# A change to a kernel

A Trainium2 kernel in raw Bass. Each change is traced through the code before it is run; then its result is given, and at the end why.

## The inputs

From the reference program:

~~~python
D_MODEL = 1024
BATCH = 1
SEQ = 1024
DEPTH = 1
DEC_BATCH = 8
DEC_SEQ = 4
PAST_LEN = 8192
PAGE_SIZE = 128
H_A = 4
DV_A = D_MODEL // H_A
DK_A = DV_A // 2
QK_A = H_A * DK_A
CONV_W = 4
H_B = 4
DV_B = D_MODEL // H_B
DK_B = DV_B // 2
QK_B = H_B * DK_B
GLA_RANK = 16
GLA_TAU = 16.0
CHUNK = 64
D_FF = ((8 * D_MODEL // 3 + 255) // 256) * 256
EPS = 1e-6
SPLIT_SIZES = (2 * QK_A, H_A * DV_A, H_A * DV_A, H_A, H_A,
               QK_B, QK_B, H_B * DV_B, H_B * DV_B, GLA_RANK,
               D_MODEL, D_MODEL)
N_IN = 2 * QK_A + 2 * H_A * DV_A + 2 * H_A + 2 * QK_B + 2 * H_B * DV_B + GLA_RANK + 2 * D_MODEL
kernel_name = "hybrid_mlstm_gla_adaln_step"
_drawn_inputs = setup_inputs
def setup_inputs(seed: int = 0) -> dict:
    key = jax.random.key(seed)
    ks = jax.random.split(key, 32)
    nrm = jax.random.normal
    D = D_MODEL
    inp = {}
    inp["x_prompt"] = nrm(ks[0], (BATCH, SEQ, D), jnp.float32)
    inp["x_sample"] = nrm(ks[1], (DEC_BATCH, DEC_SEQ, D), jnp.float32)
    inp["state_conv"] = nrm(ks[2], (DEPTH, DEC_BATCH, CONV_W - 1, 2 * QK_A), jnp.float32)
    inp["state_C"] = 0.1 * nrm(ks[3], (DEPTH, DEC_BATCH, H_A, DK_A, DV_A), jnp.float32)
    inp["state_n"] = nrm(ks[4], (DEPTH, DEC_BATCH, H_A, DK_A), jnp.float32)
    inp["state_m"] = 0.5 * nrm(ks[5], (DEPTH, DEC_BATCH, H_A), jnp.float32)
    inp["state_S"] = (DK_B ** -0.5) * nrm(ks[6], (DEPTH, DEC_BATCH, H_B, DK_B, DV_B), jnp.float32)
    inp["c_prompt"] = nrm(ks[7], (BATCH, D), jnp.float32)
    inp["c_sample"] = nrm(ks[8], (DEC_BATCH, D), jnp.float32)
    inp["g_norm1"] = 1.0 + 0.05 * nrm(ks[9], (DEPTH, D), jnp.float32)
    inp["g_norm2"] = 1.0 + 0.05 * nrm(ks[10], (DEPTH, D), jnp.float32)
    inp["w_ada"] = 0.5 * D ** -0.5 * nrm(ks[11], (DEPTH, D, 6 * D), jnp.float32)
    inp["b_ada"] = 0.02 * nrm(ks[12], (DEPTH, 6 * D), jnp.float32)
    inp["w_in"] = D ** -0.5 * nrm(ks[13], (DEPTH, D, N_IN), jnp.float32)
    inp["conv_w"] = 0.5 * nrm(ks[14], (DEPTH, CONV_W, 2 * QK_A), jnp.float32)
    inp["conv_b"] = 0.02 * nrm(ks[15], (DEPTH, 2 * QK_A), jnp.float32)
    inp["b_igate"] = 0.1 * nrm(ks[16], (DEPTH, H_A), jnp.float32)
    inp["b_fgate"] = jnp.linspace(3.0, 6.0, H_A, dtype=jnp.float32)[None, :] + 0.1 * nrm(ks[17], (DEPTH, H_A), jnp.float32)
    inp["g_head_a"] = 1.0 + 0.05 * nrm(ks[18], (DEPTH, H_A, DV_A), jnp.float32)
    inp["w_alpha"] = GLA_RANK ** -0.5 * nrm(ks[19], (DEPTH, GLA_RANK, QK_B), jnp.float32)
    inp["b_alpha"] = 2.0 + 0.1 * nrm(ks[20], (DEPTH, QK_B), jnp.float32)
    inp["g_head_b"] = 1.0 + 0.05 * nrm(ks[21], (DEPTH, H_B, DV_B), jnp.float32)
    inp["w_out"] = D ** -0.5 * nrm(ks[22], (DEPTH, D, D), jnp.float32)
    inp["w_ffn_gate"] = D ** -0.5 * nrm(ks[23], (DEPTH, D, D_FF), jnp.float32)
    inp["w_ffn_up"] = D ** -0.5 * nrm(ks[24], (DEPTH, D, D_FF), jnp.float32)
    inp["w_ffn_down"] = D_FF ** -0.5 * nrm(ks[25], (DEPTH, D_FF, D), jnp.float32)
    inp["g_final"] = 1.0 + 0.05 * nrm(ks[26], (D,), jnp.float32)
    return inp
def setup_inputs(seed=0):
    import zlib
    import numpy as np
    out = dict(_drawn_inputs(seed))
    spreads = {}
    factors = {'g_head_a': 7.318, 'g_head_b': 5.242, 'g_norm2': 3.851}
    for name, (base, spread) in spreads.items():
        noise = np.random.default_rng([zlib.crc32(name.encode()), seed]).standard_normal(out[name].shape)
        drawn = base * np.exp(spread * noise) if base else spread * noise
        out[name] = __import__('jax').numpy.asarray(drawn.astype(out[name].dtype))
    for name, factor in factors.items():
        out[name] = (out[name] * factor).astype(out[name].dtype)
    return out
~~~

## The kernel

This version passes the check below. Parts that the changes do not touch are left out, as marked.

~~~python
from contextlib import ExitStack
import concourse.bass as bass
from concourse import mybir
F32 = mybir.dt.float32
F32R = mybir.dt.float32r
BF16 = mybir.dt.bfloat16
U8 = mybir.dt.uint8
ALU = mybir.AluOpType
ACT = mybir.ActivationFunctionType
P = 128
D = 1024
KC = D // P
SEQ = 1024
NSEQ, SLEN = 8, 4
NS = NSEQ * SLEN
T = SEQ + NS
NC = SEQ // P
NT = NC + 1
# ... lines 19 to 24 left out
EPS = 1e-6
# ... lines 26 to 28 left out
NPC = 3
PC = T // NPC
NCOND = 1 + NSEQ
# ... lines 32 to 63 left out
class Steps:
    def __init__(self, engine, sem, per=0):
        self.e, self.sem, self.per, self.base, self.n, self.i = engine, sem, per, None, 0, 0
# ... lines 67 to 73 left out
    def did(self, ins):
        ins.then_inc(self.sem, 1)
        self.n += 1
        return self.n
    def link(self, ins):
        self.did(ins)
        self.e.wait_ge(self.sem, self.value())
def bc(ap, n):
    return ap.to_broadcast(list(ap.shape[:-1]) + [n])
def mid(ap, n):
    return ap.unsqueeze(1).to_broadcast([ap.shape[0], n, ap.shape[1]])
def setup_phase(nc, g, a):
    with ExitStack() as ctx:
        sb = lambda n, s, d=F32: ctx.enter_context(nc.sbuf_tensor(n, s, d))
        sem = lambda n: ctx.enter_context(nc.semaphore(n))
        xs = sb("x_rows", [P, NT, D])
        vr = sb("vec_rows", [P, P])
# ... lines 91 to 120 stand in the diff
            @block.sync
            def _(sp):
                def small(dst, src):
                    sp.dma_start(dst, src).then_inc(s_small, 16)
# ... lines 125 to 131 left out
                small(vr[V_AL:NV, :], a["b_alpha"].rearrange("o (r c) -> (o r) c", c=P))
                small(cr[0:1, :], a["c_prompt"])
                small(cr[1:NCOND, :], a["c_sample"])
# ... lines 135 to 147 stand in the diff
                ge = ALU.is_ge
                def keep(v, base, pattern, chan, fill=0.0, op=ge):
                    st.link(pool.affine_select(out=v, in_=v, compare_op=op, fill=fill, base=base,
# ... lines 151 to 174 left out
                st.link(pool.tensor_copy(lmf[:, NL - 1, :], g.ident[:, :]))
                st.link(pool.tensor_copy(g.lmask[:, :, :], lmf[:, :, :]))
# ... lines 177 to 184 stand in the diff
                                       ALU.subtract).then_inc(s_lo, 1)
# ... lines 186 to 192 stand in the diff
                                 g.ident[0:NCOND, 0:NCOND])
                pe.transpose(SMALLB[:, O_N:O_N + NSEQ * H], nr[:, :], g.ident[0:NSEQ * H, 0:NSEQ * H])
                m = NSEQ * (W4 - 1)
                last = None
                for k in range(KC):
                    if O_S + (k + 1) * m > 512:
                        raise ValueError("the small transposes outgrow their bank")
# ... lines 200 to 215 stand in the diff
                        n = P if t < NC else NS
                        last = pe.transpose(bank(u)[:, (t - 4 * q) * P:(t - 4 * q) * P + n], xs[0:n, t, k * P:(k + 1) * P],
                                            g.ident[0:n, 0:n])
# ... lines 219 to 237 stand in the diff
                dve.memset(ssq[:, :], 1.0).then_inc(s_t, 1)
                dve.wait_ge(s_tr, 1)
                dve.tensor_copy(cT[:, :, :], SMALLB[:, O_C:O_N].rearrange("p (k c) -> p k c", c=NCOND)).then_inc(s_trc, 1)
                st.link(dve.tensor_copy(g.vec[:, 0:NV], SMALLB[:, O_V:O_V + NV]))
                dve.tensor_copy(g.n0T[:, :], SMALLB[:, O_N:O_S])
# ... lines 243 to 264 stand in the diff
                    else:
                        v = tmp[:, u % NTMP, 0:NS].rearrange("p (b r) -> p b r", r=SLEN)
# ... lines 267 to 272 stand in the diff
         "L": ["o0", "g0", "o1", "g1"]}
NS_TILES, NW_TILES = len(TILES["S"]), len(TILES["A"])
COLUMN = {("A", "q"): (C_QB, DK), ("A", "k"): (C_KB, DK), ("A", "v"): (C_VB, DV), ("A", "o"): (C_OA, DV), ("A", "g"): (C_GA, DV),
          ("B", "q"): (C_QA, DK), ("B", "k"): (C_KA, DK), ("B", "v"): (C_VA, DV), ("B", "o"): (C_RB, DV), ("B", "g"): (C_GB, DV)}
# ... lines 277 to 283 stand in the diff
    "B": [("sums", 0)] + [(f"level{l}", 4 + 3 * l) for l in range(NL)] + [("keys", 27), ("masked", 28)]
    + [("conv_q", 6), ("taps_q", 8), ("silu_q", 10), ("vt0", 14), ("conv_k", 18), ("taps_k", 20), ("silu_k", 22), ("vt1", 26), ("gate_r0", 30), ("gate_r1", 42)]
# ... lines 286 to 341 left out
def mixer_phase(nc, g, a, loops=True):
    with ExitStack() as ctx:
        sb = lambda n, s, d=F32: ctx.enter_context(nc.sbuf_tensor(n, s, d))
        sem = lambda n: ctx.enter_context(nc.semaphore(n))
        RAW, SPL = 4, 2
        raw = sb("w_raw", [P, RAW, 4, P])
        Wh = sb("w_hi", [P, SPL, 4, P], F32R)
        Wl = sb("w_lo", [P, SPL, 4, P], F32R)
        Q = [sb("q_a", [P, T]), sb("q_b", [P, T])]
        K = [sb("k_a", [P, T]), sb("k_b", [P, T])]
        V = [sb("v_a", [P, NT, VX]), sb("v_b", [P, NT, VX])]
# ... lines 353 to 355 left out
        G = sb("gate", [P, 2, T])
        TG = sb("gate_t", [P, T])
        AT = sb("scores_t", [P, T])
        QD = sb("q_decayed", [P, T])
        KD = sb("k_decayed", [P, NT * P])
        TA = sb("temp_a", [P, T])
        TB = sb("temp_b", [P, T])
        ST = sb("sample_state", [P, NSEQ, VX])
        SS = sb("state", [P, 2, VX])
        M = sb("mix", [P, 2, T])
        HS = sb("sample_heads", [P, VX])
        QM = sb("q_masked", [P, NSEQ, NS])
        rows = sb("gate_rows", [P, T])
        cols = sb("gate_cols", [P, NT, 3 * H])
# ... lines 370 to 378 left out
        ssq = sb("head_ssq", [P, NT])
# ... lines 380 to 385 left out
        s_hi, s_lo, s_used = sem("w_hi_made"), sem("w_lo_made"), sem("w_used")
# ... lines 387 to 390 left out
        s_small, s_init = sem("small_in"), sem("buffers_set")
        s_dve, s_pool = sem("dve_chain"), sem("pool_chain")
        s_r1, s_r2, s_r3, s_rows = sem("rows_x"), sem("rows_exp"), sem("rows_args"), sem("rows_ready")
# ... lines 394 to 399 left out
        s_ms, s_sq, s_hn = sem("head_ms_ready"), sem("head_sqrt"), sem("heads_normed")
        s_gr, s_gate, s_sum = sem("gate_r"), sem("gate_ready"), sem("mixers_summed")
        s_mst = sem("mix_stored")
        s_x, s_nab, s_ln, s_b = sem("alpha_x"), sem("alpha_nab"), sem("alpha_ln"), sem("b_sums")
# ... lines 404 to 419 left out
        def piece(w, i, l, c):
            per = 3 * 2 * NW_TILES
            if w == "S":
                k, j = 3 * l + c, 0
            else:
                k, j = 3 * (NS_TILES + l + (NW_TILES if isB(w) else 0)) + c, i
            return static(j, per, k, 4)
# ... lines 427 to 447 left out
        RB = lambda n: g.ps[4 + n % NRB]
        free = lambda n: s_free[n % NRB]
        PARTS = [(0, 512), (512, 512), (SEQ, NS)]
# ... lines 451 to 470 left out
        with nc.Block() as block:
# ... lines 472 to 685 left out
            def _(act):
# ... lines 687 to 738 left out
                def window(w, i):
# ... lines 740 to 742 left out
                    for x in TIMELINE[w]:
# ... lines 744 to 753 left out
                        if name == "rows":
                            act.wait_ge(s_r1, 1)
# ... lines 756 to 766 stand in the diff
                            act.activation(Z[:, 0:ZO], CV[:, 0:ZO], ACT.Tanh, scale=0.5).then_inc(s_th, 1)
                        elif name in ("vt0", "vt1"):
                            j = int(name[2])
                            dst = V[0 if w in "SB" else 1]
# ... lines 771 to 805 left out
                        elif name in CHAIN or name == "sample_out":
# ... lines 807 to 809 left out
                            dst = v[:, c, 0:vw] if c < NC else HS[0:NS, 0:vw]
# ... lines 811 to 879 left out
            def _(dve):
# ... lines 881 to 1117 left out
                def rows_stage():
                    I, X, LF, B_, MM = M[0:H, 0, :], M[0:H, 1, :], AT[0:H, :], QD[0:H, :], TA[0:H, :]
# ... lines 1120 to 1152 left out
def ffn_phase(nc, g, a, loops=True):
    with ExitStack() as ctx:
        sb = lambda n, s, d=F32: ctx.enter_context(nc.sbuf_tensor(n, s, d))
        sem = lambda n: ctx.enter_context(nc.semaphore(n))
        RING = 4
        raw = sb("f_raw", [P, RING, 4, P])
        Wh = sb("f_hi", [P, RING, 4, P], F32R)
        Wl = sb("f_lo", [P, RING, 4, P], F32R)
        X = sb("x_t", [P, KC, T])
        NXR = 4
        XR = sb("x_tile", [P, NXR, D])
        SQ = sb("squares", [P, T])
        SQT = sb("square", [P, T])
        TH = sb("ffn_tanh", [P, T])
        SG = sb("ffn_silu", [P, T])
# ... lines 1168 to 1174 stand in the diff
        co = AC[0:KEEP, 0:D]
        stn = sb("n_rows_out", [H * NCOND, P])
        fss = sb("final_small", [P, NT, 4])
        OT, GF = XR, SQT
# ... lines 1179 to 1181 left out
        s_hi, s_lo, s_used = sem("f_hi_made"), sem("f_lo_made"), sem("f_used")
        s_piece = sem("f_pieces_full")
        s_pf = [sem(f"f_bank_free{n}") for n in range(4)]
        s_ml, s_xl = [sem(f"mix_loaded{m}") for m in range(KC)], [sem(f"x_row_loaded{m}") for m in range(NXR)]
# ... lines 1186 to 1196 stand in the diff
        w_out = a["w_out"][0].rearrange("(k p) n -> p k n", p=P)
        w_gate = a["w_ffn_gate"][0].rearrange("(k p) n -> p k n", p=P)
# ... lines 1199 to 1204 left out
        class Place:
# ... lines 1206 to 1212 left out
            def half(self, k):
                per, base = self.halves
                s, turns = static(self.j, per, base + k, RING)
                return s, turns, self.j * per + (base + k)
            def piece(self, k):
                per, base = self.pieces
                return static(self.j, per, base + k, 4)
# ... lines 1220 to 1222 left out
        def out_place(n):
            return Place(0, ["out"] * n, None)
# ... lines 1225 to 1241 left out
        def source(kind, b, k):
            if kind == "out":
                return w_out[:, 4 * k:4 * k + 4, bass.ds(b * P, P)]
            if kind == "proj":
                t, h = k // 2, k % 2
                src = w_gate if t % 2 == 0 else w_up
                return src[:, 4 * h:4 * h + 4, bass.ds(b * (2 * P) + (t // 2) * P, P)]
            n0, f = k // 2, k % 2
            rows = w_down[bass.ds(b * (2 * P) + f * P, P), 512 * n0:512 * n0 + 512]
# ... lines 1251 to 1258 left out
        def wait_full(e, kind, pl, k):
# ... lines 1260 to 1265 left out
            else:
                t, c = k // 3, k % 3
                if c == 2:
                    e.wait_ge(s_used, pl.half(2 * t + 1)[2] + 1)
# ... lines 1270 to 1275 stand in the diff
            @block.sync
            def _(sp):
                def load_x(t):
                    n = P if t < NC else NS
                    src = a["x_prompt"][0, t * P:(t + 1) * P, :] if t < NC else a["x_sample"].rearrange("b t d -> (b t) d")
                    sp.dma_start(XR[0:n, t % NXR, :], src).then_inc(s_xl[t % NXR], 16)
# ... lines 1282 to 1291 left out
                def step(kind, b, par, pl):
# ... lines 1293 to 1300 left out
                    for k in range(HALVES[kind]):
                        if kind == "out" and b == 0:
                            continue
                        s, turns, before = pl.half(k)
                        wait(sp, s_lo, before - (RING - 1))
# ... lines 1306 to 1308 left out
                sp.wait_ge(s_hl, KC)
                sp.dma_start(GF[:, 0:D], gf).then_inc(s_gf, 16)
# ... lines 1311 to 1338 stand in the diff
                                last.then_inc(s_used, 1)
                            elif h == 1:
# ... lines 1341 to 1352 stand in the diff
                            sl = []
                            for f in range(2):
                                s, _, before = pl.half(2 * nh + f)
                                pe.wait_ge(s_lo, before + 1)
                                sl.append(s)
                            for r in range(12):
                                n, c = r // 3, r % 3
                                bnk, turns = pl.piece(12 * nh + r)
# ... lines 1361 to 1367 left out
                                    last.then_inc(s_used, 2)
# ... lines 1369 to 1385 stand in the diff
                        last = pe.transpose(MISC[half_][0:KEEP, k * P:(k + 1) * P], g.pk[:, kk, :], g.ident[:, :])
                pe.transpose(MISC[2][0:H * NCOND, 0:P], g.nout[:, :], g.ident[:, :]).then_inc(s_co, 1)
                pe.wait_ge(s_cc, 2)
                for t in range(NT):
                    pe.wait_ge(s_xl[t % NXR], 16 * (t // NXR + 1))
# ... lines 1391 to 1401 left out
                bnk, turns = lastp.piece(23)
                pe.wait_ge(s_pf[bnk], turns + 1)
# ... lines 1404 to 1414 stand in the diff
                def hi(pl, k):
                    s, turns, before = pl.half(k)
                    act.wait_ge(s_w[s], turns * 16 + 16)
                    wait(act, s_used, before - (RING - 1))
                    act.activation(Wh[:, s], raw[:, s], ACT.Copy).then_inc(s_hi, 1)
                def step(kind, b, par, pl):
# ... lines 1421 to 1426 stand in the diff
                            act.wait_ge(s_h, k + 1)
                            act.activation(g.Hh[:, k, :], (SQT, TH, SG)[k % 3][:, :], ACT.Copy).then_inc(s_hh, 1)
# ... lines 1429 to 1439 left out
                def gate(b, f, pl):
                    for c in range(NPC):
                        wait_full(act, "proj", pl, 6 * f + c)
                        bnk, _ = pl.piece(6 * f + c)
                        c0, w = span(c)
                        act.activation(TH[:, c0:c0 + w], g.ps[bnk][:, 0:w], ACT.Tanh, scale=0.5).then_inc(s_th, 1)
                def up(b, f, par, pl):
                    for c in range(NPC):
                        bnk, turns = pl.piece(6 * f + 3 + c)
                        act.wait_ge(s_pf[bnk], turns + 1)
                        c0, w = span(c)
                        act.activation(Ah[:, par, f, c0:c0 + w], AC[:, c0:c0 + w], ACT.Copy).then_inc(s_ah, 1)
                ahead(hi, out_place(0), 0)
                for m in range(KC):
# ... lines 1454 to 1469 stand in the diff
                    s, _, before = pl.half(k)
                    pool.wait_ge(s_hi, before + 1)
                    wait(pool, s_used, before - (RING - 1))
                    pool.tensor_tensor(Wl[:, s], raw[:, s], Wh[:, s].bitcast(F32), ALU.subtract).then_inc(s_lo, 1)
                def squares(n):
                    bnk, turns = out_place(n).piece(2)
                    pool.wait_ge(s_pf[bnk], turns + 1)
                    if n == 0:
                        pool.tensor_tensor(SQ[:, :], X[:, 0, :], X[:, 0, :], ALU.mult).then_inc(s_sq, 1)
                    else:
                        pool.wait_ge(s_sq, n)
                        st.link(pool.tensor_tensor(SQT[:, :], X[:, n, :], X[:, n, :], ALU.mult))
                        pool.tensor_tensor(SQ[:, :], SQ[:, :], SQT[:, :], ALU.add).then_inc(s_sq, 1)
                def step(kind, b, par, pl):
                    if kind == "out":
                        ahead(lo, pl, 1)
# ... lines 1486 to 1492 stand in the diff
                    elif kind == "proj":
# ... lines 1494 to 1506 left out
                st = Steps(pool, s_pool)
                ahead(lo, out_place(0), 0)
                for m in range(KC):
                    if m % 3 != 1:
                        pool.wait_ge(s_mh, m + 1)
                        pool.tensor_tensor(g.Hl[:, m, :], mixed(m).bitcast(F32), g.Hh[:, m, :].bitcast(F32), ALU.subtract).then_inc(s_mlo, 1)
                run(pool, step)
# ... lines 1514 to 1520 stand in the diff
                            if c == NPC - 1:
# ... lines 1522 to 1527 stand in the diff
                        dve.tensor_scalar(small[:, 0, 0:NC], sums[:, 0:NC, 0], 1.0 / D, EPS, ALU.mult, ALU.add)
                        dve.tensor_scalar(small[0:NS, 0, NC:NT], sums[0:NS, NC:NT, 0], 1.0 / D, EPS, ALU.mult, ALU.add).then_inc(s_ms, 1)
                        link(dve.scalar_tensor_tensor(am[:, :, :], g.ada[:, 4 * KC:5 * KC, :], 1.0,
# ... lines 1531 to 1542 stand in the diff
                                dve.wait_ge(s_hl, k - 2)
# ... lines 1544 to 1551 left out
                    elif kind == "proj":
                        for f in range(2):
                            n = b * 6 + 3 * f
                            for c in range(NPC):
                                c0, w = span(c)
                                bnk, _ = pl.piece(6 * f + c)
# ... lines 1558 to 1560 left out
                            for c in range(NPC):
                                c0, w = span(c)
                                bnk, bt = pl.piece(6 * f + 3 + c)
# ... lines 1564 to 1575 left out
                def add_prompt(kind, pl, k, n, c, vec):
                    wait_full(dve, kind, pl, k)
                    bnk, _ = pl.piece(k)
                    c0, w = span(c)
                    m = min(w, SEQ - c0)
                    dve.scalar_tensor_tensor(X[:, n, c0:c0 + m], g.ps[bnk][:, 0:m], g.ada[:, vec + n, 0:1], X[:, n, c0:c0 + m],
                                             ALU.mult, ALU.add).then_inc(s_pf[bnk], 1)
                def samples(kind, pl, k, n, vec, count):
                    wait_full(dve, kind, pl, k)
                    bnk, _ = pl.piece(k)
                    wait(dve, s_stm, count * 2 - 2)
                    dve.tensor_tensor(seqv(stm[:, :]), seqv(g.ps[bnk][:, PC - NS:PC]), bc(g.ada[:, vec + n, 1:NCOND].unsqueeze(2), SLEN),
# ... lines 1588 to 1593 stand in the diff
                for b in range(2):
                    dve.tensor_copy(co[0:KEEP, 512 * b:512 * b + 512], MISC[b][0:KEEP, :])
                dve.tensor_copy(stn[:, :], MISC[2][0:H * NCOND, 0:P]).then_inc(s_cc, 2)
                for t in range(NT):
                    n = P if t < NC else NS
                    for b in range(2):
                        u = 2 * t + b
                        dve.wait_ge(s_xt, u + 1)
                        dve.tensor_copy(X[:, 4 * b:4 * b + 4, t * P:t * P + n],
                                        MISC[u % 4][:, :].rearrange("p (k t) -> p k t", t=P)[:, :, 0:n]).then_inc(s_xe, 1)
                    if t % 3 == 1:
                        dve.wait_ge(s_mh, t + 1)
                        dve.tensor_tensor(g.Hl[:, t, :], mixed(t).bitcast(F32), g.Hh[:, t, :].bitcast(F32), ALU.subtract).then_inc(s_mlv, 1)
# ... lines 1607 to 1625 stand in the diff
    a = dict(a, **outs)
# ... lines 1627 to 1629 left out
    with ExitStack() as ctx:
        sb = lambda n, s, d=F32: ctx.enter_context(nc.sbuf_tensor(n, s, d))
        g.ps = [ctx.enter_context(nc.psum_tensor(f"bank{n}", [P, 512], F32)) for n in range(8)]
        g.Hh = sb("h_hi", [P, KC, T], F32R)
        g.Hl = sb("h_lo", [P, KC, T], F32R)
        g.ident = sb("identity", [P, P])
        g.ones = sb("ones", [P, P])
# ... lines 1637 to 1643 left out
        g.cT = sb("c_t", [P, KC, NCOND])
# ... lines 1645 to 1648 left out
        g.nout = sb("n_out", [P, H * NCOND])
# ... lines 1650 to 1677 left out
~~~

## The check

Each version is built for the chip and then run in the instruction-level simulator with its race detector on. The run must end, and the outputs must be finite and agree with the reference within bounds. A version can fail by a data race, a semaphore race, a deadlock, NaN or inf, wrong values, a read of memory that it has not written, or a refusal by the build. The simulator fills memory that was never written with NaN and refuses most reads of bytes that still belong to an earlier tile. The race detector takes semaphore waits and drains, with what follows from them, as order. Queue order serves between TensorE's matmuls and transposes, except in the row-tile case below; on another engine it does not order a compute instruction's write after an earlier compute instruction's read, whatever the distance. It also counts as data races, when nothing orders them, two engines on one PSUM bank and 32-partition quadrant, reads included; two matmuls from different row tiles of one tiling mode into one bank and quadrant; and two Pool instructions in which different Q7 cores both read or both write the same 16 partitions, the cores being counted from each operand's start partition. A wait on an engine's compute instruction covers its earlier compute instructions. Most reads of SBUF or PSUM bytes last written under another tensor's name are refused, padding included.

## Change 1, to the kernel above

~~~diff
--- before.py
+++ after.py
@@ -91,30 +91,33 @@
         cr = sb("c_rows", [NCOND, D])
         nr = sb("n_rows", [NSEQ * H, DK])
         sr = sb("sconv_rows", [NSEQ * (W4 - 1), D])
-        NW = 3
-        wa = sb("w_ada_ring", [P, NW, KC, 2 * P])
+        NW, KH, NA = 4, 2, 4
+        wa = sb("w_ada_ring", [P, NW, KC // KH, 512])
+        ar = sb("ada_rows", [NCOND, NA * 512])
         lmf = sb("level_masks_f", [P, NL, P])
         cT = g.cT
         am = sb("norm1_mult", [P, KC, NCOND])
         junk = sb("junk", [P, D])
         ssq = sb("ssq", [P, NT])
         rstd = sb("rstd", [P, NT])
-        NTMP = 3
+        NTMP = 4
         tmp = sb("h_tmp", [P, NTMP, 4 * P])
-        s_small, s_x = sem("small_loaded"), sem("x_loaded")
+        s_small, s_x = sem("small_loaded"), [sem(f"x_loaded{t}") for t in range(NT)]
         s_wa = [sem(f"w_ada_loaded{i}") for i in range(NW)]
         s_const, s_pool = sem("constants"), sem("pool_steps")
         s_tr, s_trc = sem("small_transposed"), sem("small_copied")
-        s_adau, s_ada = sem("w_ada_used"), sem("ada_full")
+        s_adau, s_arow, s_ada = sem("w_ada_used"), sem("ada_rows_copied"), sem("ada_turned")
         s_ssq, s_t, s_sqrt, s_xn = sem("ssq_done"), sem("ms_done"), sem("sqrt_done"), sem("x_normed")
         s_dve = sem("dve_steps")
         s_xt = sem("x_transposed")
-        s_ht, s_hi, s_lo = sem("h_affine"), sem("h_hi"), sem("h_lo")
+        s_ht, s_hi, s_lo, s_lov = sem("h_affine"), sem("h_hi"), sem("h_lo"), sem("h_lo_by_vector")
         units = [(k, q) for q in range(3) for k in range(KC)]
         NB = 4
         bank = lambda u: g.ps[u % NB]
         SMALLB, ADAB = g.ps[4], g.ps[5]
         O_V, O_C, O_N, O_S = 0, P, P + KC * NCOND, P + KC * NCOND + NSEQ * H
+        EARLY = (6, 14)
+        GROUPS = [(0, 4), (4, 8), (8, NT)]
         def cols(q):
             return (q * 4 * P, 4 * P) if q < 2 else (SEQ, NS)
         with nc.Block() as block:
@@ -135,13 +138,17 @@
                 small(nr[:, :], a["state_n"].rearrange("o b h d -> (o b h) d"))
                 small(sr[:, :], a["state_conv"].rearrange("o b j c -> (o b j) c"))
                 wsrc = a["w_ada"][0].rearrange("(k p) n -> p k n", p=P)
-                for n in range(KC):
+                for n in range(NA * KH):
                     if n >= NW:
                         sp.wait_ge(s_adau, n - NW + 1)
-                    sp.dma_start(wa[:, n % NW], wsrc[:, :, n * 2 * P:(n + 1) * 2 * P]).then_inc(s_wa[n % NW], 16)
-                    if n == 1:
-                        sp.dma_start(xs[:, 0:NC, :], a["x_prompt"][0].rearrange("(t p) d -> p t d", p=P)).then_inc(s_x, 16)
-                        sp.dma_start(xs[0:NS, NC, :], a["x_sample"].rearrange("b t d -> (b t) d")).then_inc(s_x, 16)
+                    j, h = n // KH, n % KH
+                    src = wsrc[:, h * KC // KH:(h + 1) * KC // KH, j * 512:(j + 1) * 512]
+                    sp.dma_start(wa[:, n % NW], src).then_inc(s_wa[n % NW], 16)
+                for t in range(NT):
+                    if t < NC:
+                        sp.dma_start(xs[:, t, :], a["x_prompt"][0, t * P:(t + 1) * P, :]).then_inc(s_x[t], 16)
+                    else:
+                        sp.dma_start(xs[0:NS, t, :], a["x_sample"].rearrange("b t d -> (b t) d")).then_inc(s_x[t], 16)
             @block.gpsimd
             def _(pool):
                 st = Steps(pool, s_pool)
@@ -177,8 +184,10 @@
                 st.link(pool.memset(g.reset[:, :], 1.0))
                 st.link(pool.memset(g.reset[:, 0:SEQ].rearrange("p (c t) -> p c t", t=P)[:, :, 0:1], 0.0))
                 st.link(pool.memset(g.reset[:, SEQ:T].rearrange("p (b t) -> p b t", t=SLEN)[:, :, 0:1], 0.0))
-                pool.memset(g.nout[:, :], 0.0).then_inc(s_const, 1)
+                pool.memset(g.nout[:, :], 0.0)
                 for u, (k, q) in enumerate(units):
+                    if u % 2:
+                        continue
                     c0, n = cols(q)
                     pool.wait_ge(s_hi, u + 1)
                     pool.tensor_tensor(g.Hl[:, k, c0:c0 + n], tmp[:, u % NTMP, 0:n], g.Hh[:, k, c0:c0 + n].bitcast(F32),
@@ -186,7 +195,7 @@
             @block.tensor
             def _(pe):
                 pe.wait_ge(s_small, 12 * 16)
-                pe.wait_ge(s_const, 2)
+                pe.wait_ge(s_const, 1)
                 pe.transpose(SMALLB[:, O_V:O_V + NV], vr[0:NV, :], g.ident[0:NV, 0:NV])
                 for k in range(KC):
                     pe.transpose(SMALLB[:, O_C + k * NCOND:O_C + (k + 1) * NCOND], cr[:, k * P:(k + 1) * P],
@@ -200,16 +209,23 @@
                     last = pe.transpose(SMALLB[:, O_S + k * m:O_S + (k + 1) * m], sr[:, k * P:(k + 1) * P], g.ident[0:m, 0:m])
                 last.then_inc(s_tr, 1)
                 pe.wait_ge(s_trc, 1)
-                for n in range(2 * KC):
-                    if n % 2 == 0:
-                        pe.wait_ge(s_wa[(n // 2) % NW], 16 * (n // 2 // NW + 1))
-                    for k in range(KC):
-                        last = pe.matmul(ADAB[:, n * NCOND:(n + 1) * NCOND], wa[:, (n // 2) % NW, k, (n % 2) * P:(n % 2 + 1) * P],
-                                         cT[:, k, :], start=(k == 0), stop=(k == KC - 1))
-                    if n % 2:
-                        last.then_inc(s_adau, 1)
-                pe.wait_ge(s_xn, NT)
+                for n in range(NA * KH):
+                    j, h = n // KH, n % KH
+                    pe.wait_ge(s_wa[n % NW], 16 * (n // NW + 1))
+                    if h == 0 and j >= 2:
+                        pe.wait_ge(s_arow, j - 1)
+                    for k in range(KC // KH):
+                        last = pe.matmul(g.ps[6 + j % 2][0:NCOND, :], cT[:, h * KC // KH + k, :], wa[:, n % NW, k, :],
+                                         start=(h == 0 and k == 0), stop=(h == KH - 1 and k == KC // KH - 1))
+                    last.then_inc(s_adau, 1)
+                for j in range(NA):
+                    pe.wait_ge(s_arow, j + 1)
+                    for n in range(4 * j, 4 * j + 4):
+                        last = pe.transpose(ADAB[:, n * NCOND:(n + 1) * NCOND], ar[:, n * P:(n + 1) * P], g.ident[0:NCOND, 0:NCOND])
+                last.then_inc(s_ada, 1)
                 for u, (k, q) in enumerate(units):
+                    if k == 0:
+                        pe.wait_ge(s_xn, GROUPS[q][1])
                     if u >= NB:
                         pe.wait_ge(s_ht, u - NB + 1)
                     for t in range(4 * q, min(4 * q + 4, NT)):
@@ -219,19 +235,28 @@
                     last.then_inc(s_xt, 1)
             @block.scalar
             def _(act):
-                act.wait_ge(s_x, 32)
                 act.wait_ge(s_t, 1)
-                for t in range(NT):
+                def squares(t):
                     n = P if t < NC else NS
                     if t:
                         act.wait_ge(s_ssq, t)
+                    act.wait_ge(s_x[t], 16)
                     act.activation(junk[0:n, :], xs[0:n, t, :], ACT.Square, accum_out=ssq[0:n, t:t + 1]).then_inc(s_ssq, 1)
-                act.wait_ge(s_t, 2)
-                act.activation(rstd[:, :], ssq[:, :], ACT.Sqrt).then_inc(s_sqrt, 1)
+                def root(q):
+                    t0, t1 = GROUPS[q]
+                    act.wait_ge(s_t, q + 2)
+                    act.activation(rstd[:, t0:t1], ssq[:, t0:t1], ACT.Sqrt).then_inc(s_sqrt, 1)
+                for t in range(*GROUPS[0]):
+                    squares(t)
+                root(0)
                 for u, (k, q) in enumerate(units):
+                    if u in EARLY:
+                        root(EARLY.index(u) + 1)
                     c0, n = cols(q)
                     act.wait_ge(s_ht, u + 1)
                     act.activation(g.Hh[:, k, c0:c0 + n], tmp[:, u % NTMP, 0:n], ACT.Copy).then_inc(s_hi, 1)
+                    if u < NT - 4:
+                        squares(4 + u)
             @block.vector
             def _(dve):
                 st = Steps(dve, s_dve)
@@ -243,22 +268,37 @@
                 m = NSEQ * (W4 - 1)
                 dve.tensor_copy(g.sconvT[:, :, :], SMALLB[:, O_S:O_S + KC * m].rearrange("p (k c) -> p k c", c=m))
                 st.link(dve.tensor_scalar(g.vec[:, V_HA:V_AL], g.vec[:, V_HA:V_AL], 0.25, None, ALU.mult))
-                dve.wait_ge(s_ssq, NT)
-                dve.tensor_scalar(ssq[:, :], ssq[:, :], 1.0 / D, EPS, ALU.mult, ALU.add).then_inc(s_t, 1)
-                dve.wait_ge(s_sqrt, 1)
-                st.link(dve.reciprocal(ssq[:, :], rstd[:, :]))
-                for t in range(NT):
-                    n = P if t < NC else NS
-                    dve.tensor_scalar(xs[0:n, t, :], xs[0:n, t, :], ssq[0:n, t:t + 1], None, ALU.mult).then_inc(s_xn, 1)
-                dve.wait_ge(s_adau, KC)
+                for j in range(NA):
+                    dve.wait_ge(s_adau, KH * (j + 1))
+                    dve.tensor_copy(ar[:, j * 512:(j + 1) * 512], g.ps[6 + j % 2][0:NCOND, :]).then_inc(s_arow, 1)
+                dve.wait_ge(s_ada, 1)
                 st.link(dve.tensor_tensor(g.ada[:, 0:2 * KC, :], ADAB[:, 0:2 * KC * NCOND].rearrange("p (n c) -> p n c", c=NCOND),
                                           bc(g.vec[:, 0:2 * KC].unsqueeze(2), NCOND), ALU.add))
                 st.link(dve.scalar_tensor_tensor(am[:, :, :], g.ada[:, KC:2 * KC, :], 1.0,
                                                  bc(g.vec[:, V_G1:V_G1 + KC].unsqueeze(2), NCOND), ALU.add, ALU.mult))
+                def normed(q):
+                    t0, t1 = GROUPS[q]
+                    dve.wait_ge(s_ssq, t1)
+                    dve.tensor_scalar(ssq[:, t0:t1], ssq[:, t0:t1], 1.0 / D, EPS, ALU.mult, ALU.add).then_inc(s_t, 1)
+                    dve.wait_ge(s_sqrt, q + 1)
+                    st.link(dve.reciprocal(ssq[:, t0:t1], rstd[:, t0:t1]))
+                    for t in range(t0, t1):
+                        n = P if t < NC else NS
+                        dve.tensor_scalar(xs[0:n, t, :], xs[0:n, t, :], ssq[0:n, t:t + 1], None, ALU.mult).then_inc(s_xn, 1)
+                def lower(u):
+                    k, q = units[u]
+                    c0, n = cols(q)
+                    dve.wait_ge(s_hi, u + 1)
+                    dve.tensor_tensor(g.Hl[:, k, c0:c0 + n], tmp[:, u % NTMP, 0:n], g.Hh[:, k, c0:c0 + n].bitcast(F32),
+                                      ALU.subtract).then_inc(s_lov, 1)
                 for u, (k, q) in enumerate(units):
+                    if u == 0:
+                        normed(0)
+                    if u in EARLY:
+                        normed(EARLY.index(u) + 1)
                     dve.wait_ge(s_xt, u + 1)
                     if u >= NTMP:
-                        dve.wait_ge(s_lo, u - NTMP + 1)
+                        dve.wait_ge(s_lov if u % 2 else s_lo, (u - NTMP) // 2 + 1)
                     if q < 2:
                         dve.tensor_scalar(tmp[:, u % NTMP, :], bank(u)[:, :], am[:, k, 0:1], g.ada[:, k, 0:1],
                                           ALU.mult, ALU.add).then_inc(s_ht, 1)
@@ -267,6 +307,9 @@
                         st.link(dve.tensor_tensor(v, bank(u)[:, 0:NS].rearrange("p (b r) -> p b r", r=SLEN),
                                                   bc(am[:, k, 1:NCOND].unsqueeze(2), SLEN), ALU.mult))
                         dve.tensor_tensor(v, v, bc(g.ada[:, k, 1:NCOND].unsqueeze(2), SLEN), ALU.add).then_inc(s_ht, 1)
+                    if u >= 2 and u % 2 == 0:
+                        lower(u - 1)
+                lower(len(units) - 1)
 TILES = {"S": ["small", "q", "v0", "k", "v1"],
          "A": ["q", "v0", "k", "v1", "o0", "g0", "o1", "g1"],
          "B": ["q", "v0", "k", "v1", "o0", "g0", "o1", "g1"],
@@ -277,7 +320,7 @@
 CHAIN = [f"chunk{c}" for c in range(NC)]
 SAMPLE = [f"sample{b}" for b in range(NSEQ)]
 AT_SLOT = {
-    "S": [("rows", 6), ("conv_q", 14), ("taps_q", 14), ("silu_q", 17), ("vt0", 19), ("rows_t", 21), ("conv_k", 24), ("taps_k", 24), ("silu_k", 28), ("vt1", 29)],
+    "S": [("rows", 6), ("rows_exp", 13), ("conv_q", 14), ("taps_q", 14), ("silu_q", 17), ("vt0", 19), ("rows_t", 21), ("conv_k", 24), ("taps_k", 24), ("silu_k", 28), ("vt1", 29)],
     "A": [("select", 0), ("decay", 1), ("scores", 4), ("interq", 6), ("keys", 8), ("masked", 9), ("vt0", 14), ("vt1", 26)]
     + [(s, 11 + 2 * n) for n, s in enumerate(CHAIN)] + [("sample_out", 28)] + [(s, 29 + n) for n, s in enumerate(SAMPLE)]
     + [("gate0", 37), ("alpha", 38), ("norm", 39), ("turn0", 44), ("gate1", 47), ("turn1", 47)],
@@ -756,11 +799,13 @@
                             act.activation(TB[0:H, :], TB[0:H, :], ACT.Exp).then_inc(s_r2, 1)
                             act.wait_ge(s_r2, 1)
                             act.activation(TB[0:H, :], TB[0:H, :], ACT.Ln, bias=1.0).then_inc(s_r2, 1)
+                        elif name == "rows_exp":
                             act.wait_ge(s_r3, 1)
                             act.activation(rows[32:32 + H, :], TB[0:H, :], ACT.Exp)
                             act.activation(G[32:32 + H, 0, :], VS[0:H, :], ACT.Exp)
                             act.activation(wcr[:, :], me[:, 3, :], ACT.Exp)
                             act.activation(G[64:64 + H, 0, :], TA[0:H, :], ACT.Exp, scale=-1.0).then_inc(s_rows, 1)
+                            act.wait_ge(s_rows, 1)
                         elif name in ("silu_q", "silu_k"):
                             m = (0 if w == "S" else i * 2 + 2) + (2 if name[-1] == "k" else 1)
                             act.wait_ge(s_cv, m)
@@ -1168,7 +1213,6 @@
         AC = sb("ffn_act", [P, T])
         Ah = sb("act_hi", [P, 2, 2, T], F32R)
         Al = sb("act_lo", [P, 2, 2, T], F32R)
-        RD = sb("rstd_rows", [P, P])
         small = sb("norm_small", [P, 4, NT])
         am = sb("norm2_mult", [P, KC, NCOND])
         stm = sb("sample_temp", [P, NS])
@@ -1186,11 +1230,12 @@
         s_mh, s_mlo, s_mlv = sem("mix_hi"), sem("mix_lo"), sem("mix_lo_by_vector")
         s_xt, s_xe = sem("x_turned"), sem("x_taken")
         s_sq, s_sum, s_ms, s_rt, s_rd, s_rb = sem("squares_summed"), sem("norm2_sums"), sem("norm2_ms"), sem("norm2_sqrt"), sem("norm2_rows"), sem("norm2_bcast")
+        s_sql, s_row, s_rowc = sem("last_squares"), sem("norm2_row"), sem("norm2_row_copied")
         s_h, s_hh, s_hl = sem("h2_ready"), sem("h2_hi"), sem("h2_lo")
         s_th, s_ah, s_al = sem("tanh_ready"), sem("act_hi_made"), sem("act_lo_made")
         s_co, s_cc, s_out = sem("states_turned"), sem("states_copied"), sem("stored")
         s_gf = sem("final_gain")
-        s_y = [sem("y_stored0"), sem("y_stored1")]
+        s_y = [sem(f"y_stored{m}") for m in range(NXR)]
         s_stm = sem("samples_gated")
         s_ft, s_fs, s_fm, s_fr, s_fo = sem("final_turned"), sem("final_ssq"), sem("final_ms"), sem("final_sqrt"), sem("final_rows")
         s_dve, s_pool = sem("f_dve_chain"), sem("f_pool_chain")
@@ -1270,6 +1315,8 @@
                 else:
                     e.wait_ge(s_piece, pl.full(2 * t + c) + 1)
         MISC = g.ps[4:8]
+        ENDB = g.ps[4:8] + g.ps[0:4]
+        NE = len(ENDB) // 2
         PARTS = [(0, 512), (512, 512), (SEQ, NS)]
         seqv = lambda v: v.rearrange("p (b t) -> p b t", t=SLEN)
         with nc.Block() as block:
@@ -1311,28 +1358,30 @@
                 for t in range(NT):
                     sp.wait_ge(s_fo, t + 1)
                     if t < NC:
-                        sp.dma_start(a["y_prompt"][0, t * P:(t + 1) * P, :], OT[:, t % 2, 0:D]).then_inc(s_y[t % 2], 16)
+                        sp.dma_start(a["y_prompt"][0, t * P:(t + 1) * P, :], OT[:, t % NXR, 0:D]).then_inc(s_y[t % NXR], 16)
                     else:
-                        sp.dma_start(a["y_sample"].rearrange("b t d -> (b t) d"), OT[0:NS, t % 2, 0:D]).then_inc(s_y[t % 2], 16)
+                        sp.dma_start(a["y_sample"].rearrange("b t d -> (b t) d"), OT[0:NS, t % NXR, 0:D]).then_inc(s_y[t % NXR], 16)
                 sp.wait_ge(s_out, 16 * 4)
-                for m in range(2):
-                    sp.wait_ge(s_y[m], 16 * ((NT - m + 1) // 2))
+                for m in range(NXR):
+                    sp.wait_ge(s_y[m], 16 * len(range(m, NT, NXR)))
             @block.tensor
             def _(pe):
-                def tile3(pl, k, t, rhs_hi, rhs_lo, mix=False):
+                def tile3(pl, t, mix=False, first=False):
                     for h in range(2):
                         s, _, before = pl.half(2 * t + h)
                         pe.wait_ge(s_lo, before + 1)
                         if mix:
                             pe.wait_ge(s_mlo, len([m for m in range(4 * h + 4) if m % 3 != 1]))
                             pe.wait_ge(s_mlv, len([m for m in range(4 * h + 4) if m % 3 == 1]))
+                        if first:
+                            pe.wait_ge(s_hl, 4 * h + 4)
                         for c in range(NPC):
                             bnk, turns = pl.piece(3 * t + c)
                             if h == 0:
                                 wait(pe, s_pf[bnk], turns)
                             c0, n = span(c)
                             for kk in range(4):
-                                for m, (x, y) in enumerate(((Wh, rhs_hi), (Wh, rhs_lo), (Wl, rhs_hi))):
+                                for m, (x, y) in enumerate(((Wh, g.Hh), (Wh, g.Hl), (Wl, g.Hh))):
                                     last = pe.matmul(g.ps[bnk][:, 0:n], x[:, s, kk, :], y[:, 4 * h + kk, c0:c0 + n],
                                                      start=(h == 0 and kk == 0 and m == 0), stop=(h == 1 and kk == 3 and m == 2))
                             if c == NPC - 1:
@@ -1341,12 +1390,10 @@
                                 last.then_inc(s_piece, 1)
                 def step(kind, b, par, pl):
                     if kind == "out":
-                        tile3(pl, 0, 0, g.Hh, g.Hl, mix=(b == 0))
+                        tile3(pl, 0, mix=(b == 0))
                     elif kind == "proj":
-                        if isinstance(b, int) and b == 0:
-                            pe.wait_ge(s_hl, KC)
                         for t in range(4):
-                            tile3(pl, 0, t, g.Hh, g.Hl)
+                            tile3(pl, t, first=(t == 0 and isinstance(b, int) and b == 0))
                     elif kind == "down":
                         pe.wait_ge(s_al, b * 6 + 6)
                         for nh in range(2):
@@ -1369,17 +1416,21 @@
                                 else:
                                     last.then_inc(s_piece, 1)
                     elif kind == "norm2":
-                        pe.wait_ge(s_sq, KC)
+                        pe.wait_ge(s_sq, KC - 1)
+                        pe.wait_ge(s_sql, 1)
                         pe.wait_ge(s_xe, 2 * NT)
+                        for b, (c0, m) in enumerate(PARTS):
+                            pe.matmul(MISC[b][0:1, 0:m], g.ones[:, 0:1], SQ[:, c0:c0 + m], start=True, stop=False)
+                            pe.matmul(MISC[b][0:1, 0:m], g.ones[:, 0:1], SG[:, c0:c0 + m], start=False, stop=True).then_inc(s_row, 1)
+                        pe.wait_ge(s_rowc, len(PARTS))
                         for t in range(NT):
                             n = P if t < NC else NS
-                            last = pe.matmul(MISC[3][0:n, 64 + 2 * t:65 + 2 * t], SQ[:, t * P:t * P + n], g.ones[:, 0:1], start=True, stop=True)
+                            last = pe.transpose(MISC[3][0:n, 64 + 2 * t:65 + 2 * t], TH[0:1, t * P:t * P + n], g.ident[0:1, 0:1])
                         last.then_inc(s_sum, 1)
-                        for t in range(NT):
-                            pe.wait_ge(s_rd, t + 1)
-                            n = P if t < NC else NS
-                            dst = MISC[t // 4][:, (t % 4) * P:(t % 4) * P + n]
-                            pe.matmul(dst, RD[0:n, :], g.ident[0:n, 0:n], start=True, stop=True).then_inc(s_rb, 1)
+                        pe.wait_ge(s_rd, 1)
+                        for b, (c0, m) in enumerate(PARTS):
+                            n = P if b < 2 else NS
+                            pe.matmul(MISC[b][:, 0:m], g.ones[0:n, :], SQ[0:n, c0:c0 + m], start=True, stop=True).then_inc(s_rb, 1)
                 for half_ in range(2):
                     for k in range(4):
                         kk = 4 * half_ + k
@@ -1404,11 +1455,10 @@
                 for t in range(NT):
                     n = P if t < NC else NS
                     for b in range(2):
-                        u = 2 * t + b
-                        if u >= 4:
-                            pe.wait_ge(s_fo, (u - 4) // 2 + 1)
+                        if t >= NE and b == 0:
+                            pe.wait_ge(s_fo, t - NE + 1)
                         for k in range(4):
-                            last = pe.transpose(MISC[u % 4][0:n, k * P:(k + 1) * P], X[:, 4 * b + k, t * P:t * P + n], g.ident[:, :])
+                            last = pe.transpose(ENDB[2 * (t % NE) + b][0:n, k * P:(k + 1) * P], X[:, 4 * b + k, t * P:t * P + n], g.ident[:, :])
                         last.then_inc(s_ft, 1)
             @block.scalar
             def _(act):
@@ -1421,6 +1471,9 @@
                     if kind == "out":
                         ahead(hi, pl, 1)
                     elif kind == "norm2":
+                        for b, (c0, m) in enumerate(PARTS):
+                            act.wait_ge(s_row, b + 1)
+                            act.activation(TH[0:1, c0:c0 + m], MISC[b][0:1, 0:m], ACT.Copy).then_inc(s_rowc, 1)
                         act.wait_ge(s_ms, 1)
                         act.activation(small[:, 1, :], small[:, 0, :], ACT.Sqrt).then_inc(s_rt, 1)
                         for k in range(KC):
@@ -1454,16 +1507,18 @@
                     act.wait_ge(s_ml[m], 16)
                     act.activation(g.Hh[:, m, :], mixed(m).bitcast(F32), ACT.Copy).then_inc(s_mh, 1)
                 run(act, step)
-                for t in range(NT):
+                for t in range(NT + 1):
                     n = P if t < NC else NS
                     for b in range(2):
-                        act.wait_ge(s_ft, 2 * t + b + 1)
-                        if 2 * t + b:
-                            act.wait_ge(s_fs, 2 * t + b)
-                        act.activation(TH[0:n, 0:512], MISC[(2 * t + b) % 4][0:n, :], ACT.Square,
-                                       accum_out=fss[0:n, t, b:b + 1]).then_inc(s_fs, 1)
-                    act.wait_ge(s_fm, t + 1)
-                    act.activation(fss[:, t, 2:3], fss[:, t, 2:3], ACT.Sqrt).then_inc(s_fr, 1)
+                        if t < NT:
+                            act.wait_ge(s_ft, 2 * t + b + 1)
+                            if 2 * t + b:
+                                act.wait_ge(s_fs, 2 * t + b)
+                            act.activation(TH[0:n, 0:512], ENDB[2 * (t % NE) + b][0:n, :], ACT.Square,
+                                           accum_out=fss[0:n, t, b:b + 1]).then_inc(s_fs, 1)
+                    if t:
+                        act.wait_ge(s_fm, t)
+                        act.activation(fss[:, t - 1, 2:3], fss[:, t - 1, 2:3], ACT.Sqrt).then_inc(s_fr, 1)
             @block.gpsimd
             def _(pool):
                 def lo(pl, k):
@@ -1486,7 +1541,6 @@
                         if b:
                             squares(b - 1)
                     elif kind == "norm2":
-                        squares(KC - 1)
                         for k in range(KC):
                             pool.wait_ge(s_hh, k + 1)
                             pool.tensor_tensor(g.Hl[:, k, :], (SQT, TH, SG)[k % 3][:, :], g.Hh[:, k, :].bitcast(F32), ALU.subtract).then_inc(s_hl, 1)
@@ -1514,7 +1568,7 @@
             @block.vector
             def _(dve):
                 st = Steps(dve, s_dve)
-                link = st.link
+                link, did = st.link, st.did
                 def step(kind, b, par, pl):
                     if kind == "out":
                         for c in range(NPC):
@@ -1522,6 +1576,10 @@
                                 samples("out", pl, c, b, 2 * KC, b + 1)
                             add_prompt("out", pl, c, b, c, 2 * KC)
                     elif kind == "norm2":
+                        dve.wait_ge(s_stm, 2 * KC)
+                        bnk, turns = out_place(KC - 1).piece(NPC - 1)
+                        dve.wait_ge(s_pf[bnk], turns + 1)
+                        dve.tensor_tensor(SG[:, :], X[:, KC - 1, :], X[:, KC - 1, :], ALU.mult).then_inc(s_sql, 1)
                         dve.wait_ge(s_out, 16 * 4)
                         dve.wait_ge(s_sum, 1)
                         sums = MISC[3][:, 64:64 + 2 * NT].rearrange("p (t o) -> p t o", o=2)
@@ -1531,12 +1589,10 @@
                                                       bc(g.vec[:, V_G2:V_G2 + KC].unsqueeze(2), NCOND), ALU.add, ALU.mult))
                         dve.wait_ge(s_rt, 1)
                         link(dve.reciprocal(small[:, 2, :], small[:, 1, :]))
-                        for t in range(NT):
-                            if t:
-                                dve.wait_ge(s_rb, t)
-                            dve.tensor_scalar(RD[:, :], g.ones[:, :], small[:, 2, t:t + 1], None, ALU.mult).then_inc(s_rd, 1)
-                        dve.wait_ge(s_rb, NT)
-                        dve.wait_ge(s_sq, KC)
+                        did(dve.tensor_tensor(SQ[:, 0:SEQ].rearrange("p (c t) -> p c t", t=P), mid(g.ident[:, :], NC),
+                                              bc(small[:, 2, 0:NC].unsqueeze(2), P), ALU.mult))
+                        dve.tensor_scalar(SQ[0:NS, SEQ:T], g.ident[0:NS, 0:NS], small[0:NS, 2, NC:NT], None, ALU.mult).then_inc(s_rd, 1)
+                        dve.wait_ge(s_rb, len(PARTS))
                         for k in range(KC):
                             t = (SQT, TH, SG)[k % 3]
                             if k >= 3:
@@ -1588,6 +1644,16 @@
                                       ALU.mult).then_inc(s_stm, 1)
                     dve.wait_ge(s_stm, count * 2 - 1)
                     dve.tensor_tensor(X[:, n, SEQ:T], X[:, n, SEQ:T], stm[:, :], ALU.add).then_inc(s_stm, 1)
+                def rows_out(t):
+                    n = P if t < NC else NS
+                    dve.wait_ge(s_fr, t + 1)
+                    link(dve.reciprocal(fss[:, t, 3:4], fss[:, t, 2:3]))
+                    if t >= NXR:
+                        dve.wait_ge(s_y[t % NXR], 16 * (t // NXR))
+                    for b in range(2):
+                        ins = dve.scalar_tensor_tensor(OT[0:n, t % NXR, 512 * b:512 * b + 512], ENDB[2 * (t % NE) + b][0:n, :], fss[0:n, t, 3:4],
+                                                       GF[0:n, 512 * b:512 * b + 512], ALU.mult, ALU.mult)
+                    ins.then_inc(s_fo, 1)
                 dve.memset(small[:, 0, :], 1.0)
                 dve.memset(fss[:, :, :], 1.0)
                 dve.wait_ge(s_co, 1)
@@ -1607,19 +1673,14 @@
                 dve.wait_ge(s_xe, 2 * NT)
                 run(dve, step)
                 dve.wait_ge(s_gf, 16)
-                for t in range(NT):
-                    n = P if t < NC else NS
-                    dve.wait_ge(s_fs, 2 * t + 2)
-                    link(dve.tensor_tensor(fss[0:n, t, 2:3], fss[0:n, t, 0:1], fss[0:n, t, 1:2], ALU.add))
-                    dve.tensor_scalar(fss[:, t, 2:3], fss[:, t, 2:3], 1.0 / D, EPS, ALU.mult, ALU.add).then_inc(s_fm, 1)
-                    dve.wait_ge(s_fr, t + 1)
-                    link(dve.reciprocal(fss[:, t, 3:4], fss[:, t, 2:3]))
-                    if t >= 2:
-                        dve.wait_ge(s_y[t % 2], 16 * (t // 2))
-                    for b in range(2):
-                        ins = dve.scalar_tensor_tensor(OT[0:n, t % 2, 512 * b:512 * b + 512], MISC[(2 * t + b) % 4][0:n, :], fss[0:n, t, 3:4],
-                                                       GF[0:n, 512 * b:512 * b + 512], ALU.mult, ALU.mult)
-                    ins.then_inc(s_fo, 1)
+                for t in range(NT + 1):
+                    if t < NT:
+                        n = P if t < NC else NS
+                        dve.wait_ge(s_fs, 2 * t + 2)
+                        link(dve.tensor_tensor(fss[0:n, t, 2:3], fss[0:n, t, 0:1], fss[0:n, t, 1:2], ALU.add))
+                        dve.tensor_scalar(fss[:, t, 2:3], fss[:, t, 2:3], 1.0 / D, EPS, ALU.mult, ALU.add).then_inc(s_fm, 1)
+                    if t:
+                        rows_out(t - 1)
 class Shared:
     pass
 def build(nc, a, outs, loops=True):
~~~

### Trace

1. The diff in order.
- Setup buffers: `wa` becomes [P,4,4,512], `ar` [9,2048] is new, `tmp` has 4 slots, `s_x` becomes nine semaphores, and `s_arow` and `s_lov` are new.
- Setup SP: eight half loads of `w_ada`, then nine row loads of `xs`.
- Setup Pool: `g.nout` memset loses its increment; Pool makes only even units of `g.Hl`.
- Setup PE: waits `s_const` 1, makes adaLN rows in banks 6 and 7, turns them into bank 5, and waits `s_xn` per group.
- Setup ACT and DVE: squares, roots and scaling by `GROUPS`; DVE makes odd units through `lower`.
- Mixer: `rows_exp` leaves `rows` and runs at slot 13 of "S", with a wait on `s_rows`.
- FFN: `RD` goes; norm2 uses row sums, `TH` row 0 and a diagonal in `SQ`; `SG` holds the last square; `tile3` waits on `s_hl` by halves.
- FFN end: `ENDB` has eight banks, `OT` four slots, `s_y` four semaphores, and ACT and DVE are skewed by one row.

2. Space. Setup grows by 8192 (`wa`) + 8192 (`ar`) + 2048 (`tmp`) bytes per partition. Its visible large buffers are `xs` 36864, `wa` 32768, `ar` 8192, `tmp` 8192, `junk`, `cr`, `sr` 4096 each, beside `Hh` and `Hl` at 33792 each: about 166 KB, with small tensors and masks beside. The Trainium skill's SBUF page leaves about 208 KiB, and the setup sum stays below that. FFN shrinks by 512 bytes.

3. The weight ring. SP load n goes to slot n%4 and for n>=4 waits `s_adau` n-3. PE waits `s_wa[n % NW]` at 16*(n//4+1): n=0 gives 16, n=4 slot 0 gives 32, n=7 slot 3 gives 32. Load 4 waits for `s_adau` 1, after PE finished slot 0. Only one load per slot semaphore is in flight. For h=1, source rows start at `h*KC//KH` = 4, matching `cT[:, 4 + k, :]`.

4. The row banks. j=0 and 1 fill banks 6 and 7; j=2 waits `s_arow` 1, the copy of j=0; j=3 waits 2. DVE copies j after `s_adau` 2, 4, 6, 8, which counts both halves. Could DVE read a bank while PE writes it? At j=1, PE is in bank 7 and DVE in bank 6. Accumulation starts only at h=0,k=0 and stops at h=1,k=3; one group is open per bank. Output [9,512] fp32 is exactly one bank. Closed.

5. Turning rows. Tile n reads `ar[:, n*P:(n+1)*P]`, [9,128], into bank 5 columns 9n to 9n+9; the last ends at 144. `s_arow` j+1 precedes each four, and `s_ada` comes on the last transpose. DVE's former wait `s_adau` KC for `ADAB` becomes `s_ada` 1. The layout per column is the old one: modulation feature on partitions, condition along the free dimension.

6. `s_const` 1. PE needs `g.ident` for its first transposes. The removed increment sat on the final memset, so the remaining one is earlier; the line carrying it is left out. No printed PE line of setup needs `g.nout`. The later readers of `g.nout` lie in later phases, beyond the block's end; `Hl`'s last units have no other wait either, before or after the change.

7. Norm groups. ACT makes squares 0 to 3, then `root(0)` waits `s_t` 2. DVE's `normed(0)` waits `s_ssq` 4, raises `s_t` to 2, waits `s_sqrt` 1, and scales rows 0 to 3 to `s_xn` 4, which PE awaits at u=0. Is there a cycle at the middle groups? ACT makes squares 4 to 8 after units 0 to 4. DVE at u=6 needs `s_ssq` 8, made after ACT unit 3; that needs `s_ht` 4, already given. ACT then meets `root(1)` at u=6 with `s_t` 3, and has needed only `s_ht` 6. At u=14 the values are `s_ssq` 9, `s_t` 4, `s_sqrt` 3. PE asks `s_xn` 8 at u=8 and 9 at u=16, both produced earlier. No cycle.

8. Bytes of that group. ACT may write `ssq` column 8 while DVE's `normed(1)` writes columns 4 to 7: disjoint. DVE scales `xs` row t only after `s_ssq` covers ACT's read, and ACT waited `s_x[t]`. Row 8 uses 32 partitions; `ssq` elsewhere has the 1.0 memset. Closed.

9. The shared `tmp` ring. Unit u takes slot u%4 and waits for u-4, of equal parity. u=4 waits `s_lo` 1 (Pool unit 0); u=5 waits `s_lov` 1 (`lower(1)`, issued at u=2); u=7 waits `s_lov` 2 (`lower(3)`, at u=4); u=23 waits `s_lov` 10 (`lower(19)`, at u=20). Both consumers waited `s_hi`, so ACT's read is covered. The trip u=22 issues `lower(21)`, and `lower(23)` follows after the loop. `lower(13)` at u=14 needs `s_hi` 14, which ACT gives before its `root(2)`. Closed.

10. Mixer. `rows_exp` reads `TB`, `VS`, `TA` and `me` after `s_r3` and is placed before `conv_q` at 14; `rows_t` at 21 is later. The added `act.wait_ge(s_rows, 1)` orders ACT's own later writes after these reads. Who next overwrites `TB` or `TA`, and whether another engine waits `s_rows` between slots 6 and 13, stands in left-out lines. This remains the unseen risk. No printed line shows an overwrite in that gap.

11. Norm2 sums. Pool reaches `squares(6)`, so `s_sq` 7 = KC-1. DVE writes `SG` from X row 7 after `s_stm` 16 and `s_pf` for piece 23, hence after its own adds. PE accumulates `SQ` and then `SG` into partition 0 of banks 4, 5, 6 with sizes 512, 512, 32. Each pair is consecutive, so no second start falls between them. ACT copies bank b after `s_row` b+1 while PE may be in b+1. `s_rowc` 3 precedes the transposes of `TH[0:1, ...]`, K=1, into bank 7 column 64+2t. Their 9 columns are exactly what `sums[..., 0]` reads, with 32 partitions for t=8.

12. The diagonal. Is `SQ` still read when DVE overwrites it? `s_sum` follows PE's reads. `SQ[p, 128c+t]` = ident[p,t]*small[p,2,c]; ones-times-SQ gives the chunk's rstd on all partitions. The sample part uses 32 rows, with ones[0:32]. `s_rd` is on the second write and covers the first. Banks 4 to 6 are free because ACT's copies raised `s_rowc`. Old placement `MISC[t // 4]` at (t%4)*P equals the new ranges.
The removed DVE wait on `s_sq` protected `SQT`; PE's `s_sq` 7 precedes `s_rb`, so Pool's last `SQT` read is covered. `TH` and `SG` reads by PE precede `s_sum`.

13. `tile3` first use. h=0 waits `s_hl` 4, h=1 waits 8; it reads `Hh` and `Hl` indices 4h to 4h+3, while ACT and Pool write other indices. `gate` writes `TH` only after a full piece, which needs h=1 and so `s_hl` 8. PE uses banks 0 to 3 while DVE reads 4 to 6. Closed.

14. End. Rows 0 to 3 take ENDB pairs (4,5), (6,7), (0,1), (2,3). Are banks 0 to 3 empty? PE waits `s_pf` for `lastp.piece(23)`, DVE's last add in queue count, which covers earlier ones. Row 4 waits `s_fo` 1; row 8 waits 5. ACT's reads come earlier through `s_fs`, `s_fm`, `s_fr`.
Skew: DVE t=1 gives `s_fm` 2, then `rows_out(0)` awaits `s_fr` 1, made by ACT at t=1 after `s_fm` 1. At t=9 ACT waits `s_fm` 9, given at DVE t=8, and `rows_out(8)` gets `s_fr` 9. PE row 4 needs only DVE trip 1. No cycle.

15. Output slots. t=4 waits `s_y[0]` 16, t=8 waits 32; the final waits are 48, 32, 32, 32, matching 3, 2, 2, 2 stores. `XR` slots were last read by PE, and DVE waited `s_xt` on them.

16. Weighing. No printed access is unordered, unwritten or miscounted. The riskiest new printed access is DVE's overwrite of `SQ`, closed by `dve.wait_ge(s_sum, 1)`. The delayed `rows_exp` leaves some doubt because its neighbours on other engines are left out. The forecast is a pass.

Verdict before the run: it passes the check (chance of passing: 79 in 100).

### Result

The version passed the check.

## Why change 1 passed

A near version failed with a data race:

~~~text
RaceCondition: Single-core race (core 0)
READ(x_t) without proper synchronization with prior op WRITE(x_t) which is DVE instruction #825, but this READ is only synchronized with DVE instructions through #824.
Prior Instruction I-11521 : DVE TensorTensor wait:S[samples_gated]>=15 out=[dt.float32@x_t_set+8416:[[8448, 128], [1, 32]]] in=[dt.float32@x_t_set+8416:[[8448, 128], [1, 32]], dt.float32@sample_temp_set:[[32, 128], [1, 32]]] op=AluOpType.add  update:S[samples_gated]++1
[cut]
~~~

From that version to this one:

~~~diff
--- before.py
+++ after.py
@@ -1577,4 +1577,7 @@
                             add_prompt("out", pl, c, b, c, 2 * KC)
                     elif kind == "norm2":
+                        dve.wait_ge(s_stm, 2 * KC)
+                        bnk, turns = out_place(KC - 1).piece(NPC - 1)
+                        dve.wait_ge(s_pf[bnk], turns + 1)
                         dve.tensor_tensor(SG[:, :], X[:, KC - 1, :], X[:, KC - 1, :], ALU.mult).then_inc(s_sql, 1)
                         dve.wait_ge(s_out, 16 * 4)
~~~

The most fragile new access is DVE's square `dve.tensor_tensor(SG[:, :], X[:, KC - 1, :], X[:, KC - 1, :], ALU.mult)`. It reads all of row 7 of `X` just after DVE wrote that row.

In `step("out", 7)`, `samples(..., b + 1)` runs with count 8. Its multiply raises `s_stm` to 15, DVE waits for 15, and its add into `X[:, n, SEQ:T]` raises it to 16. Then `add_prompt` for c=2 writes the row's last prompt columns and increments the `s_pf` semaphore of piece 23.

The near version lacked the three lines before the square. Its message names that add: it waits `samples_gated` at 15 and writes at element 8416, which is 7*1056+1024, the sample columns of row 7. The READ was synchronized only through DVE #824, one short of the add, #825. The reader is likely the `SG` square, since the differing lines stand directly before it.

`dve.wait_ge(s_stm, 2 * KC)` waits for 16 and so for that add. `dve.wait_ge(s_pf[bnk], turns + 1)` covers the following prompt add. That a later DVE read needs a wait or an explicit drain is the check's rule, which the message applies here; the Trainium skill's page on VectorE says that its DRAIN does not make a same-engine read-after-write safe.

On a chip. No chip run of this version is shown, and a pass in the simulator leaves that open.

The trace in hindsight. The forecast was right. Step 11 decided it: it places the `SG` write "after `s_stm` 16 and `s_pf` for piece 23", the very waits that the near version lacked. Step 16 ranked the `SQ` overwrite as riskier, while the run that failed broke at the read of `X`. 

Steps 6 and 10 rested on left-out lines: the remaining `s_const` increment, and what other engines do between the `rows` and `rows_exp` slots. Step 14 leaned on the left-out definition of `lastp` for banks 0 to 3. The pass settles these doubts for the simulator only.

To carry over. When a read of a whole row moves onto the engine that has just updated that row in parts, check that a wait covers the last write of each part, here the sample add through `s_stm` and the prompt add through `s_pf`.
